# A change to a kernel

A Trainium2 kernel in Tile. Each change is traced through the code before it is run; then its result is given, and at the end why.

## The inputs

From the reference program:

~~~python
D_MODEL = 1024
BATCH = 1
SEQ = 2048
DEPTH = 1
D_MIX = D_MODEL
S5_WIDTH = D_MIX // 4
S5_GROUP = 16
S5_GROUPS = S5_WIDTH // S5_GROUP
S5_STATE = 64
S5_MIN_DECAY = 1e-4
GLA_WIDTH = D_MIX // 2
GLA_HEADS = 4
GLA_DV = GLA_WIDTH // GLA_HEADS
GLA_DK = GLA_DV // 2
GLA_KEY_WIDTH = GLA_HEADS * GLA_DK
GLA_GATE_RANK = 16
GLA_TAU = 16.0
GLA_CHUNK = 64
LRU_WIDTH = D_MIX - S5_WIDTH - GLA_WIDTH
LRU_BLOCKS = 8
LRU_BLOCK = LRU_WIDTH // LRU_BLOCKS
LRU_CONV = 4
LRU_C = 8.0
D_FF = 4 * D_MODEL
DEEPNORM_ALPHA = (2 * DEPTH) ** 0.25
DEEPNORM_BETA = (8 * DEPTH) ** -0.25
LN_EPS = 1e-5
RMS_EPS = 1e-6
SPLIT_SIZES = (S5_WIDTH, GLA_KEY_WIDTH, GLA_KEY_WIDTH, GLA_WIDTH, GLA_WIDTH,
               GLA_GATE_RANK, LRU_WIDTH, LRU_WIDTH)
D_IN = sum(SPLIT_SIZES)
kernel_name = 'hymba_style_s5_gla_rglru_deepnorm'
_first_inputs = setup_inputs
_narrow_inputs = setup_inputs
~~~

The reference program's inputs, by name, type and shape:

~~~text
x: float32 [1, 2048, 1024]
ln_in_g: float32 [1024]
ln_in_b: float32 [1024]
w_in: float32 [1, 1024, 2320]
s5_lambda_re: float32 [1, 16, 64]
s5_lambda_im: float32 [1, 16, 64]
s5_log_dt: float32 [1, 16]
s5_b_re: float32 [1, 16, 64, 16]
s5_b_im: float32 [1, 16, 64, 16]
s5_c_re: float32 [1, 16, 16, 64]
s5_c_im: float32 [1, 16, 16, 64]
s5_d: float32 [1, 256]
s5_w_glu: float32 [1, 256, 256]
gla_w_gate_up: float32 [1, 16, 256]
gla_b_gate: float32 [1, 256]
gla_norm_g: float32 [1, 128]
lru_conv_w: float32 [1, 4, 256]
lru_conv_b: float32 [1, 256]
lru_w_r: float32 [1, 8, 32, 32]
lru_b_r: float32 [1, 256]
lru_w_i: float32 [1, 8, 32, 32]
lru_b_i: float32 [1, 256]
lru_lambda: float32 [1, 256]
w_out: float32 [1, 1024, 1024]
ln1_g: float32 [1, 1024]
ln1_b: float32 [1, 1024]
mlp_w1: float32 [1, 1024, 4096]
mlp_w2: float32 [1, 4096, 1024]
ln2_g: float32 [1, 1024]
ln2_b: float32 [1, 1024]
~~~

## The kernel

This version passes the check below. Parts that the changes do not touch are left out, as marked.

~~~python
import itertools
import math
from contextlib import ExitStack
import concourse.bass as bass
import concourse.tile as tile
from concourse import mybir
from concourse.masks import make_identity
from concourse._compat import with_exitstack
F32 = mybir.dt.float32
F32R = mybir.dt.float32r
I32 = mybir.dt.int32
AF = mybir.ActivationFunctionType
ALU = mybir.AluOpType
P = 128
SEQ = 2048
D = 1024
KD = D // P
# ... lines 18 to 22 left out
BLK = 512
# ... lines 24 to 38 left out
):
# ... lines 40 to 43 left out
    of = out[0]
# ... lines 45 to 47 left out
    w2_v = mlp_w2[0].rearrange("(k p) c -> p k c", p=P)
# ... lines 49 to 63 left out
    G = Counted(nc.gpsimd, 0.15, 450.0)
    def load(dst, src):
        nc.sync.dma_start(dst, src)
    store = load
    def stt(E, o_, a, s, b, op0, op1, tmp=None):
        if E is V:
            V.scalar_tensor_tensor(o_, a, s, b, op0=op0, op1=op1)
        else:
            E.tensor_scalar(o_ if tmp is None else tmp, a, s, None, op0=op0)
            E.tensor_tensor(o_, o_ if tmp is None else tmp, b, op=op1)
    opened = {}
    def open_pool(nm, bufs=1, **kw):
# ... lines 76 to 84 left out
    wp = open_pool("wp", reuse_waits="tile")
# ... lines 86 to 92 left out
    h_d = dram.tile([SEQ, D], F32, name="h_d")
# ... lines 94 to 99 left out
    h1_d = dram.tile([SEQ, D], F32, name="h1_d")
# ... lines 101 to 105 left out
    def ln_gb(pool, g_ap, b_ap, nm):
        g_t = pool.tile([P, D], F32, tag="gb", name=f"g_{nm}", bufs=2)
        b_t = pool.tile([P, D], F32, tag="gb", name=f"b_{nm}", bufs=2)
# ... lines 109 to 111 left out
    def ln_steps(r, gb, nm, npool=0):
        st = smallp.tile([P, 2, 6], F32, tag="lnst", name=f"st_{nm}")
        for c in range(2):
            V.bn_stats(st[:, c, :], r[:, c * 512:(c + 1) * 512])
        yield from ln_apply(r, st, gb, nm, npool)
    def ln_apply(r, st, gb, nm, npool):
# ... lines 118 to 125 left out
        if npool:
            c = slice(D - npool, D)
# ... lines 128 to 130 left out
        if npool < D:
            c = slice(0, D - npool)
# ... lines 133 to 146 left out
    class Unit:
        def __init__(self, shape, srcs, nm, extra):
            self.shape, self.srcs, self.nm, self.extra = shape, srcs, nm, extra
            self.first = len(plan)
            self.last = self.first
# ... lines 152 to 167 left out
    def tick(us, pe, ev=None, pre=(), post=()):
        for u in us:
            u.last = len(plan)
# ... lines 171 to 173 left out
    def mm3(ps, lhs, rhs, first, last, more=False):
        T.matmul(ps, lhs[0], rhs[0], start=first, stop=False, skip_group_check=more)
        T.matmul(ps, lhs[0], rhs[1], start=False, stop=False, skip_group_check=more)
        T.matmul(ps, lhs[1], rhs[0], start=False, stop=last, skip_group_check=more)
    def add_T(col, half, nm, ev, bank=lambda nm: psum("mm", [P, BLK], nm), pre=((), ()), post=((), ())):
        box = {}
        def pe(i):
            if i == 0:
                box["ps"] = bank(f"pz_{nm}")
# ... lines 183 to 201 left out
    def bind(fn, *a):
        return lambda *b: fn(*a, *b)
    stored = {}
    def mix_store(k, tok, src):
        n = src.shape[1]
        store(mix_d[k][:, tok:tok + n], src)
# ... lines 208 to 213 left out
    def exp_acc(dst, src, pool, nm, shape, E):
# ... lines 215 to 222 left out
        yield "next"
# ... lines 224 to 226 left out
        for c in (1.0 / 720.0, 1.0 / 120.0, 1.0 / 24.0, 1.0 / 6.0, 0.5, 1.0):
            stt(E, p, p, c, r, ALU.add, ALU.mult)
            if E is G:
# ... lines 230 to 233 left out
    def lru_loads():
# ... lines 235 to 247 left out
        for wi, w in enumerate((lru_w_r, lru_w_i)):
# ... lines 249 to 323 left out
    def s5_tables(pool):
# ... lines 325 to 339 left out
        G.tensor_scalar(n, n, MAGIC, None, op0=ALU.subtract)
# ... lines 341 to 354 left out
        G.tensor_scalar(cp, cp, 1.0, None, op0=ALU.add)
# ... lines 356 to 361 left out
        yield "next"
# ... lines 363 to 372 left out
        G.tensor_scalar(n, n, 1.0, None, op0=ALU.add)
        yield "next"
# ... lines 375 to 405 left out
        yield "next"
        V.reciprocal(den, den)
        G.tensor_scalar(am1, ar, 1.0, None, op0=ALU.subtract)
# ... lines 409 to 423 left out
        for _ in range(3):
# ... lines 425 to 431 left out
        for lst in (lb, la):
            G.memset(lst[:, :, 0, 0:1], 1.0)
            G.memset(lst[:, :, 1, 0:1], 0.0)
            for i, c in enumerate((cs, sn)):
                if lst is lb:
# ... lines 437 to 442 left out
            while m < 16:
# ... lines 444 to 476 left out
    def s5_operands(pool):
# ... lines 478 to 485 left out
        yield "next"
        load(b_2[0:64], bi_v)
        load(b_2[64:128], br_v)
        yield "next"
        ct_ = pool.tile([P, 2, 2, P], F32, tag="x3", name="s5_cst")
        for hf in range(2):
            for i, (a, b) in enumerate(((s5_c_re, s5_c_im), (s5_c_im, s5_c_re))):
                load(ct_[:, hf, i, 0:64], a[0][8 * hf:8 * hf + 8].rearrange("g c p -> (g c) p"))
                load(ct_[:, hf, i, 64:128], b[0][8 * hf:8 * hf + 8].rearrange("g c p -> (g c) p"))
                yield "next"
        while "s5 powers" not in z:
            yield "next"
# ... lines 498 to 512 left out
        yield "next"
        for i, o_ in enumerate((s5["c1p"], s5["c2p"])):
# ... lines 515 to 518 left out
    def s5_chunks(pool):
# ... lines 520 to 540 left out
        for i in range(1, 8):
            store(s5w_d[16 * i:16 * i + 16, :, 4, 0:16 * i],
                  zero[16 * i:16 * i + 16, 0:16 * i].unsqueeze(1).to_broadcast([16, 16, 16 * i]))
            if i % 3 == 0:
                yield "next"
        for bt in range(8):
# ... lines 547 to 560 left out
            yield "next"
# ... lines 562 to 570 left out
            yield "next"
# ... lines 572 to 580 left out
            late.append(bind(store, toep_d[:, gs], tf))
            late.append(bind(store, s5w_d[:, gs, 0:4], w5))
            yield
        yield "next"
        yield "next"
        for i in range(8):
            store(s5w_d[16 * i:16 * i + 16, :, 4, 16 * i:P], toep_d[:, :, 0:P - 16 * i])
            if i % 4 == 3:
                yield "next"
# ... lines 590 to 592 left out
    late = []
    def wait(*keys):
        while not all(k in z for k in keys):
            yield
            yield
    def lru_work():
        pool = lpool
        pr = lru["p"]
        for sb in range(2):
            for ct in range(2):
                for b in (2 * sb, 2 * sb + 1):
# ... lines 604 to 614 left out
                    pr_, pi_ = (psum(tag, [P, BLK], f"lps_{nm}_{i}") for i, tag in enumerate(("tp", "s5")))
# ... lines 616 to 639 left out
                    late.append(bind(mix_store, 6 + ct, b * BLK, gi))
        z["lru"] = True
    gstate = {0: None, 1: None}
    def gla_unit(i, b, hp, s):
# ... lines 644 to 683 left out
        for _ in range(3):
# ... lines 685 to 705 left out
        for c in range(4):
            states.append(st)
            ns = pool.tile([P, P], F32, tag="g_s", name=f"gs_{nm}_{c}", bufs=6)
            if st is None:
# ... lines 710 to 716 left out
        for c in range(4):
            T.matmul(ov[:, c, :], sc[:, c, :], v[:, 4 * s + c, :], start=True, stop=states[c] is None)
            if states[c] is not None:
# ... lines 720 to 723 left out
        on = pool.tile([P, 4, P], F32, tag="g_x", name=f"on_{nm}")
# ... lines 725 to 727 left out
        G.tensor_tensor(ss, ss, mhalf_c.to_broadcast([P, 4]), op=ALU.pow)
# ... lines 729 to 732 left out
        for _ in range(3):
# ... lines 734 to 741 left out
        for h in range(2):
# ... lines 743 to 745 left out
            late.append(bind(mix_store, 2 + 2 * hp + h, tok, mo[:, h, :]))
# ... lines 747 to 751 left out
    def s5_batch(sb, bt, uk):
# ... lines 753 to 770 left out
        for _ in range(3):
# ... lines 772 to 792 left out
        for _ in range(3):
            yield
        py = psum("s5", [P, 2, P], f"py_{nm}")
# ... lines 796 to 803 left out
        def out_():
            store(y_d[sb * 1024:sb * 1024 + 1024, 32 * bt:32 * bt + 32].rearrange("(k j) c -> k j c", j=8),
                  yk.rearrange("k j g c -> k j (g c)"))
            z["y", sb, bt] = True
        late.append(out_)
    def s5_work():
# ... lines 810 to 813 left out
        while todo or running:
# ... lines 815 to 822 left out
            for g in list(running):
                if next(g, g) is g:
                    running.remove(g)
            if "go" in got:
                g = s5_batch(*todo.pop(0), got["u"])
                next(g)
# ... lines 829 to 831 left out
            for g in running:
                next(g)
# ... lines 834 to 840 left out
    def glu_work():
        yield from wait("s5 ready")
        pool = s5["pool"]
        for sb in range(2):
# ... lines 845 to 848 left out
            for q in range(4):
# ... lines 850 to 870 left out
                for ct in range(2):
                    late.append(bind(mix_store, ct, sb * 1024 + 256 * q, sg[:, ct, :]))
# ... lines 873 to 906 left out
    def ev_v(b, hp, t, ps):
# ... lines 908 to 918 left out
        if t == 3:
            z["v", b, hp] = vt[b, hp]
            if hp == 0:
                active.append(gz_work(b))
# ... lines 923 to 931 left out
    def ev_u(b, t, ps):
# ... lines 933 to 935 left out
        def out_():
            store(u_d[tok:tok + P, :], ur)
            if t == 3 and b % 2 == 1:
                z["u", b // 2] = True
        late.append(out_)
    rows = {}
    def x_load(b, t, pool=None, tag="row"):
        r = (pool or rowp).tile([P, D], F32, tag=tag, name=f"xr_{b}_{t}")
        load(r, xf[b * BLK + t * P:b * BLK + t * P + P, :])
        rows[b, t] = r
    def in_two(gen):
        g = []
        def one(*a):
            g.append(gen(*a))
            next(g[0])
# ... lines 951 to 954 left out
    def x_steps(b, t, npool=0):
        yield from ln_steps(rows[b, t], z["gb_in"], f"in{b}_{t}", npool)
        late.append(lambda: store(h_d[b * BLK + t * P:b * BLK + t * P + P, :], rows[b, t]))
    def h_load(b, t):
        r = rowp.tile([P, D], F32, tag="row", name=f"hr_{b}_{t}")
# ... lines 960 to 963 left out
    def wo_load(dh, k):
        st = rowp.tile([P, 2, BLK], F32, tag="row", name=f"wo_{dh}_{k}")
# ... lines 966 to 971 left out
    def u_tick(col, b, t, **kw):
        add_rows(col, b % 2, t, 256, f"u_{b}_{t}", bind(ev_u, b, t), **kw)
    def v_tick(col, b, hp, t, **kw):
        add_rows(col, b % 2, t, 272 if hp == 0 else 256, f"v{hp}_{b}_{t}", bind(ev_v, b, hp, t), **kw)
    def T_ticks(key, col, b, **kw):
        kind = key[0]
        if kind in ("q", "k"):
            ev = bind(ev_qk, kind, b, key[1], 0.125 if kind == "q" else 1.0)
        elif kind == "r":
            ev = bind(ev_r, b, key[1], key[2])
        elif kind == "lx":
            ev = bind(ev_lx, b, key[1])
        else:
            ev = bind(ev_lg, b, key[1])
# ... lines 986 to 1001 left out
    for sb in range(2):
# ... lines 1003 to 1005 left out
        if sb == 0:
            def norm(i):
                one, two = in_two(x_steps)
                return bind(one, i // 4, i % 4, NP[i // 4]), two
# ... lines 1010 to 1051 left out
        for i, (k_, c) in enumerate(zip(keys, cols)):
# ... lines 1053 to 1055 left out
                    t = 2 * i + j
                    if t < 4:
                        pre[j].append(tr(2, t, 0))
                        post[j].append(tr(2, t, 1, "s5"))
            else:
                for j in range(2):
                    t = 2 * i + j
                    if t < 4:
                        pre[j].append(bind(wo_split, 0, 2 * t))
            T_ticks(k_, c, b1, pre=pre, post=post)
        hooks["end", sb] = len(plan)
    def hook(n, fn, *a):
        plan[n][3].append(bind(fn, *a))
    for t, (nl, pool, tag) in enumerate(((1, 1, "r1"), (2, 0, "row"), (4, 0, "row"), (6, 0, "row"))):
        hook(nl, lambda t=t, pool=pool, tag=tag: x_load(1, t, z["rowx"] if pool else None, tag))
    for t in range(4):
        hook(hooks["swap", 0] - 2 + t, h_load, 2, t)
        hook(hooks["end", 0] - 2 + t, h_load, 3, t)
        hook(hooks["swap", 1] - 2 + t, wo_load, 0, 2 * t)
    accs = {}
    NT = SEQ // P
    def acc_load(i):
        r = z["accp"].tile([P, D], F32, tag="acc", name=f"acc_{i}")
        load(r, h_d[i * P:i * P + P, :])
        accs[i] = r
    mixu = {}
    def mix_unit(i, h):
        if (i, h) not in mixu:
            ks = slice(4 * h, 4 * h + 4)
            u = Unit([4, P], [((ALL, ALL, ALL), mix_d[ks, :, i * P:i * P + P].rearrange("k p t -> p k t"))],
                     f"mx_{i}_{h}", False)
            u.ready = lambda: all(stored.get((k, i // 4)) == BLK for k in range(4 * h, 4 * h + 4))
            mixu[i, h] = u
        return mixu[i, h]
    def out_tile(i, dh):
        box = {}
        def pe(h, un):
            if h == 0:
                box["ps"] = psum("s5" if dh else "mm", [P, BLK], f"po_{i}_{dh}")
            for kk in range(4):
                k = 4 * h + kk
                mm3(box["ps"], (un.tile[:, 0, kk, :], un.tile[:, 1, kk, :]),
                    (act[:, dh, k, 0, :], act[:, dh, k, 1, :]), k == 0, k == KD - 1)
        def ev():
# ... lines 1100 to 1123 stand in the diff
        for i in range(2 * NT):
            g, j = divmod(i, 4)
# ... lines 1126 to 1131 stand in the diff
            for a in range(2):
                for kh in range(2):
                    c = (4 * kh + j) * P
                    T.transpose(tp[:, 2 * a + kh, :], accs[2 * g + a][:, c:c + P], ident)
            yield
            ot = z["tjp"].tile([P, 7, P], F32, tag="tj_o", name=f"tjo_{i}", bufs=2)
            S.activation(ot[:, 0:2], tp[:, 0:2], AF.Copy)
            S.activation(ot[:, 6], tp[:, 3], AF.Copy)
            V.tensor_tensor(ot[:, 5], tp[:, 2], ot[:, 0], op=ALU.subtract)
            V.tensor_tensor(ot[:, 2], ot[:, 6], tp[:, 2], op=ALU.subtract)
            G.tensor_tensor(ot[:, 3], ot[:, 6], ot[:, 5], op=ALU.subtract)
            G.tensor_tensor(ot[:, 4], ot[:, 1], ot[:, 3], op=ALU.subtract)
            late.append(bind(lambda g, j, ot: store(
# ... lines 1145 to 1150 stand in the diff
    first_tick = {}
    order = [(i, dh) for dh in range(2) for i in range(3)]
    order += [(i, dh) for i in range(3, NT - 3) for dh in range(2)]
    order += [(i, dh) for dh in range(2) for i in range(NT - 3, NT)]
    for i, dh in order:
        first_tick.setdefault(i, len(plan))
        out_tile(i, dh)
    o1 = len(plan)
    OGLA = o0 + 32
    for t in range(4):
        hook(o0 - 2 + 2 * t, wo_load, 1, 2 * t)
        hook(o0 + 2 * t, wo_split, 1, 2 * t)
    for i in range(NT):
        hook(max(o0, first_tick[i] - 3) if i < 8 else max(OGLA, first_tick[i] - 4), acc_load, i)
    hook(o0 + 1, set_gb, "gb1", ln1_g[0], ln1_b[0], "ln1")
    ORDER = ("p1", "p2", "p7", "p6", "p3", "p4", "p5")
    INDEX = {"p1": 0, "p2": 1, "p7": 2, "p6": 3, "p4": 4, "p5": 5, "p3": 6}
    COPY = AF.Copy
    def raw_tile(shape, nm):
        return z["rawp"].tile(shape, F32, tag="raw", name=nm, bufs=2)
    def split(dst_hi, dst_lo, src):
        S.activation(dst_hi, src, COPY)
        V.tensor_tensor(dst_lo, src, f(dst_hi), op=ALU.subtract)
    sm_at = [0, 0]
    sm_slots = []
    def sm_tile(shape, nm, p3=False):
        if p3:
            while len(sm_slots) < 9:
                sm_slots.append(free.pop(0))
            pool, tag = sm_slots[7 + sm_at[1] % 2]
            sm_at[1] += 1
            return pool.tile(shape, F32R, tag=tag, name=nm, bufs=1)
        n = sm_at[0] % 7
        sm_at[0] += 1
        if n < 3:
            return rowp.tile(shape, F32R, tag="row", name=nm)
        while len(sm_slots) < n + 1:
            sm_slots.append(free.pop(0) if len(sm_slots) > 2 else None)
        pool, tag = sm_slots[n]
        return pool.tile(shape, F32R, tag=tag, name=nm, bufs=1)
    cp_at = [0, None]
    def cp_tile():
        n = cp_at[0]
        if n % 2 == 0:
            cp_at[1] = z["accp"].tile([P, 2, BLK], F32, tag="acc", name=f"cp_{n}")
        cp_at[0] += 1
        return cp_at[1][:, n % 2]
    pu_at = [0]
    def pu_tile(nm):
        n = pu_at[0] % 3
        pu_at[0] += 1
        return wst.tile([P, BLK], F32, tag=f"st{n}", name=nm, bufs=1)
    def run(groups, tasks):
        last = None
        prev = None
        n = 0
        def products(g, p):
            i = INDEX[p]
            if p == "p1":
                g.bank["a"] = z["ps2"].tile([P, BLK], F32, tag="a", name=f"pa_{g.nm}", bufs=3)
            elif p == "p2":
                g.bank["b"] = z["ps2"].tile([P, BLK], F32, tag="b", name=f"pb_{g.nm}", bufs=2)
            elif p == "p7":
                g.bank["c"] = z["ps2"].tile([P, BLK], F32, tag="c", name=f"pc_{g.nm}", bufs=2)
            ps = g.bank["b" if p == "p2" else "c" if p in ("p7", "p4") else "a"]
            terms = g.terms(i)
            for k, (lhs, rhs) in enumerate(terms):
                mm3(ps, lhs, rhs, k == 0 and p in ("p1", "p2", "p7"), k == len(terms) - 1,
                    p not in ("p1", "p2", "p7"))
        def evac():
            nonlocal last
# ... lines 1222 to 1235 stand in the diff
            prev = g
        evac()
        products(prev, "p3")
        prev.evac("p3")
        for k in sorted(tasks):
            for e in tasks[k]:
                e()
        tasks.clear()
    tasks = {}
    def task(n, fn, *a):
        tasks.setdefault(n, []).append(bind(fn, *a))
    rings = {0: [None] * 7, 1: [None] * 7}
    def ring_place(sb, i):
        if i == 6:
            return [z["ringl"].tile([P, 2, 2, BLK], F32R, tag=f"r6{hf}", name=f"ring_{sb}_{i}_{hf}") for hf in range(2)]
        if i >= 2:
            s = i - 2
            t = act[:, s // 2, 4 * (s % 2):4 * (s % 2) + 4]
        else:
            t = z["ringr"].tile([P, 4, 2, BLK], F32R, tag=f"r{i}", name=f"ring_{sb}_{i}")
        return [t[:, 0:2], t[:, 2:4]]
    def ring_load(sb, i):
        rings[sb][i] = ring_place(sb, i)
        for hf, rt in enumerate(rings[sb][i]):
            load(f(rt[:, :, 1, :]), rop_d[sb, i, 2 * hf:2 * hf + 2].rearrange("k p c -> p k c"))
    def ring_split(sb, i, hf):
        rt = rings[sb][i][hf]
        split(rt[:, :, 0, :], rt[:, :, 1, :], f(rt[:, :, 1, :]))
    class Step:
        def __init__(self, n):
            self.n, self.sb, self.c = n, n // 16, n % 16
            self.nm = f"s{n}"
            self.bank, self.op, self.out = {}, [None] * 7, {}
        def load(self):
            self.raw = raw_tile([P, KD, 2, P], f"w1_{self.nm}")
            load(self.raw, w1_v[:, :, 256 * self.c:256 * self.c + 256].rearrange("p k (i c) -> p k i c", i=2))
            r = self.raw
            self.a = {"11": r[:, 0:4, 0], "12": r[:, 4:8, 0], "21": r[:, 0:4, 1], "22": r[:, 4:8, 1]}
        def sum(self, which):
            a = self.a
            if which == 1:
                a["s1"] = z["sump"].tile([P, 4, P], F32, tag="s1", name=f"s1_{self.nm}")
                G.tensor_tensor(a["s1"], a["21"], a["22"], op=ALU.add)
            elif which == 3:
                a["s3"] = a["21"]
                G.tensor_tensor(a["s3"], a["11"], a["21"], op=ALU.subtract)
            elif which == 2:
                a["s2"] = z["sump"].tile([P, 4, P], F32, tag="s2", name=f"s2_{self.nm}")
                G.tensor_tensor(a["s2"], a["s1"], a["11"], op=ALU.subtract)
            else:
                a["s4"] = a["12"]
                G.tensor_tensor(a["s4"], a["12"], a["s2"], op=ALU.subtract)
# ... lines 1288 to 1297 left out
        def keep(self, i, nm):
            store(hid_d[self.sb, self.c, i], self.out[nm])
        def copy(self, nm, ps):
            self.out[nm] = t = pu_tile(f"{nm}_{self.nm}")
            S.activation(t, ps, COPY)
        def add(self, i, nm, ps, other):
            t = self.tile(nm)
            V.tensor_tensor(t, ps, self.out[other], op=ALU.add)
            V.scalar_tensor_tensor(t, t, 0.0, t, op0=ALU.max, op1=ALU.mult)
            self.keep(i, nm)
        def evac(self, p):
            bank = self.bank
            if p == "p1":
                self.copy("p1", bank["a"])
            elif p == "p2":
                self.add(0, "c11", bank["b"], "p1")
            elif p == "p7":
                self.copy("p7", bank["c"])
            elif p == "p6":
                self.copy("u2", bank["a"])
            elif p == "p4":
                self.add(1, "c21", bank["c"], "u2")
            elif p == "p5":
                self.add(4, "c22", bank["a"], "p7")
            else:
                t = self.tile("c12")
                S.activation(t, bank["a"], AF.Relu)
                S.activation(t, t, AF.Square)
        def hsum(self, which):
            o = self.out
            if which == 1:
                G.tensor_tensor(self.tile("s1"), o["c12"], o["c22"], op=ALU.add)
                self.keep(5, "s1")
            elif which == 3:
                o["s3"] = o["c12"]
                G.tensor_tensor(o["s3"], o["c11"], o["c12"], op=ALU.subtract)
                self.keep(2, "s3")
            elif which == 2:
                G.tensor_tensor(self.tile("s2"), o["s1"], o["c11"], op=ALU.subtract)
                self.keep(3, "s2")
            else:
                G.tensor_tensor(self.tile("s4"), o["c21"], o["s2"], op=ALU.subtract)
                self.keep(6, "s4")
    steps = [Step(n) for n in range(32)]
    hook(OGLA + 2, steps[0].load)
    for k, w in enumerate((1, 3, 2, 4)):
        hook(OGLA + 6 + 2 * k, steps[0].sum, w) if w != 4 else hook(OGLA + 18, steps[0].sum, w)
    for i in range(3):
        hook(OGLA + 12 + 2 * i, steps[0].split, i)
    hook(OGLA + 10, steps[1].load)
    for i in (2, 3):
        hook(o1 - 6 + (i - 2), ring_load, 0, i)
        for hf in range(2):
            hook(o1 - 3 + (i - 2), ring_split, 0, i, hf)
    def early_ring():
        for i in range(2):
            ring_load(0, i)
            yield
            yield
            yield
            yield
            for hf in range(2):
                ring_split(0, i, hf)
                yield
    def tail():
        n = 0
        while ("tj", 7) not in z:
            step()
            yield
        close_pool("tjp")
# ... lines 1368 to 1374 stand in the diff
        yield
    tail_gen = tail()
    def tail_step():
        next(tail_gen, None)
# ... lines 1379 to 1385 stand in the diff
        task(k, steps[0].split, i)
    for k, i in ((2, 4), (4, 5)):
        for hf in range(2):
            task(k, ring_split, 0, i, hf)
    for n in range(31):
        m = steps[n + 1]
        b = 7 * n
        if n:
            task(max(5, b - 7), m.load)
        o = 2 if n == 0 else 0
        for w, k in ((1, 0), (3, 0), (2, 1)):
            task(b + max(k, o), m.sum, w)
        for i, k in ((0, 0), (1, 1)):
            task(b + max(k, o), m.split, i)
        task(b + max(2, o), m.sum, 4)
        for i, k in ((2, 2), (3, 3), (4, 4), (5, 6), (6, 6)):
# ... lines 1402 to 1408 stand in the diff
        for hf in range(2):
            task(7 * 15 + k + 5, ring_split, 1, i, hf)
    M0 = 7 * 32
# ... lines 1412 to 1429 stand in the diff
                                                       name=f"t{which}_{self.c}_{j}", bufs=2 if own else 1)
                if which == 3:
                    G.tensor_tensor(b["t3", j], b["22", j], b["12", j], op=ALU.subtract)
                elif which == 1:
                    b["t1", j] = b["12", j]
                    G.tensor_tensor(b["t1", j], b["12", j], b["11", j], op=ALU.subtract)
                elif which == 2:
                    G.tensor_tensor(b["t2", j], b["22", j], b["t1", j], op=ALU.subtract)
                else:
                    b["t4", j] = b["21", j]
                    G.tensor_tensor(b["t4", j], b["21", j], b["t2", j], op=ALU.subtract)
        def split(self, i):
            nm = ("11", "21", "t3", "t2", "t4", "t1", "22")[i]
            if i == 6:
                t = z["ringl"].tile([P, 2, 2, BLK], F32R, tag="r60", name=f"w2o_{self.c}_6")
            else:
                h = (6 * self.c + (i if self.c else (2, 0, 1, 3, 4, 5).index(i))) % 8
                t = act[:, h // 4, 2 * (h % 4):2 * (h % 4) + 2]
            self.op[i] = t
            for j in range(2):
                split(t[:, j, 0], t[:, j, 1], self.b[nm, j])
    chunks = [Chunk(c) for c in range(8)]
    class Acc:
        def __init__(self, g):
            self.g = g
        def load(self):
            g = self.g
            if g < 4:
                if g % 2 == 0:
                    z["ra", g // 2] = z["ringr"].tile([P, 4, D], F32, tag=f"r{g // 2}", name=f"accq_{g}")
                t = z["ra", g // 2]
                self.r = [t[:, 2 * (g % 2) + i] for i in range(2)]
            elif g < 7:
                self.r = [z["accp"].tile([P, D], F32, tag="acc", name=f"accq_{g}_{i}") for i in range(2)]
            else:
                t = z["ringl"].tile([P, 2, D], F32, tag="r61", name=f"accq_{g}")
                self.r = [t[:, i] for i in range(2)]
            for i in range(2):
                tok = 256 * g + P * i
                load(self.r[i], h1_d[tok:tok + P, :])
        def scale(self):
            for r in self.r:
                S.activation(r, r, COPY, scale=ALPHA)
# ... lines 1473 to 1486 left out
            V.scalar_tensor_tensor(rs[:, 2:3], mv[:, 0:1], -1.0, rs[:, 1:2], op0=ALU.mult, op1=ALU.mult)
        def ln_apply(self, i):
            r, rs = self.r[i], z["rs2", self.g, i]
            g_t, b_t = z["gb2"]
            tok = 256 * self.g + P * i
            S.activation(r, r, AF.Identity, scale=rs[:, 1:2], bias=rs[:, 2:3])
            V.tensor_tensor(r, r, g_t, op=ALU.mult)
            for c in range(2):
                cs = slice(512 * c, 512 * c + 512)
                (V if c else G).tensor_tensor(r[:, cs], r[:, cs], b_t[:, cs], op=ALU.add)
                store(of[tok:tok + P, cs], r[:, cs])
    acc = [Acc(g) for g in range(8)]
    class Part:
        def __init__(self, n):
            self.n = n
            self.ch, self.acc = chunks[n // 8], acc[n % 8]
            self.nm = f"m{n}"
            self.bank, self.op = {}, [None] * 4
        def load(self, i):
            no = 1 if i == 3 else 2
            t = self.op[i] = sm_tile([P, 2, no, 2, P], f"ho_{self.nm}_{i}", i == 3)
            sb, tt = divmod(self.n % 8, 4)
            ops, tk = slice(2 * i, 2 * i + no), slice(tt * P, tt * P + P)
            for j in range(2):
                load(f(t[:, 1, :, j, :]), hid_d[sb, 2 * self.ch.c + j, ops, :, tk].rearrange("o p c -> p o c"))
        def split(self, i):
            t = self.op[i]
            split(t[:, 0], t[:, 1], f(t[:, 1]))
        def terms(self, i):
            o, r = self.op[i // 2], self.ch.op[i]
            return [((o[:, 0, i % 2, j], o[:, 1, i % 2, j]), (r[:, j, 0], r[:, j, 1])) for j in range(2)]
        def copy(self, ps, nm):
            t = pu_tile(f"{nm}_{self.nm}")
            S.activation(t, ps, COPY)
            return t
        def add(self, nm, E, src):
            d = self.acc.at(nm)
            E.tensor_tensor(d, d, src, op=ALU.add)
        def evac(self, p):
            bank = self.bank
            if p == "p1":
                self.p1 = self.copy(bank["a"], "p1")
            elif p == "p2":
# ... lines 1530 to 1548 stand in the diff
    task(M0 + 6, chunks[0].split, 6)
    task(M0 + 6, acc[7].load)
    for g, k in ((0, 2 - 7), (1, 4 - 7), (2, 0), (3, 2), (4, 13), (5, 15), (6, 17)):
        task(M0 + k, acc[g].load)
    for g in range(8):
        task(M0 + max(0, 7 * g - 4) if g < 4 else M0 + 7 * g - 5, acc[g].scale)
    for i, k in ((0, 0), (1, 2), (2, 3), (3, 5)):
        task(L0 + k, parts[0].load, i)
    for i, k in ((0, 4), (1, 5), (2, 7), (3, 13)):
        task(L0 + k, parts[0].split, i)
    for i, k in ((0, 3), (1, 5), (2, 7), (3, 12)):
        task(L0 + k, parts[1].load, i)
    for n in range(1, 64):
        b = M0 + 7 * (n - 1)
        for i, k in ((0, 1), (1, 2), (2, 4), (3, 9)):
            task(b + k, parts[n].split, i)
        if n + 1 < 64:
            for i, k in ((0, 2), (1, 4), (2, 6), (3, 12)):
                task(b + k, parts[n + 1].load, i)
    for c in range(7):
        ch = chunks[c + 1]
# ... lines 1570 to 1576 stand in the diff
        for i, k in ((0, 27), (1, 30)) + late_splits:
            task(b + k, ch.split, i)
    task(M0 + 56 * 7 + 6, chunks[7].split, 6)
    def gb2():
        t = raw_tile([P, 2, D], "gb2")
        z["gb2"] = t[:, 0], t[:, 1]
        for i, ap in enumerate((ln2_g[0], ln2_b[0])):
            load(t[:, i], ap.partition_broadcast(P))
# ... lines 1585 to 1593 stand in the diff
        nc.vector.memset(cst[:, i:i + 1], v)
    one_c, mhalf_c = (cst[:, i:i + 1] for i in range(2))
    for nm, shp in (("rho", [P, 16]), ("carry", [P, 16]), ("apr", [P, 16, 9]), ("api", [P, 16, 9]),
                    ("fr", [P, 16]), ("fi", [P, 16])):
        s5[nm] = const.tile(shp, F32, name=f"s5{nm}")
    slots = []
    for i in range(6):
        slots.append((wp, f"w{i}"))
    free = list(slots)
    st_free = [(wst, f"st{i}") for i in range(3)]
    NSTART = hooks["startup"]
    active = []
    gen2 = []
    gen3 = []
    after = []
    at = {"tick": -1, "dma": 0, "split": 0, "gla": 0, "gla_at": -99, "gla_n": 0}
    gla_order = [(2 * sb + i, hp, s) for sb in range(2) for hp in range(2) for i in range(2) for s in range(2)]
    def stage_weights(n, upto, limit=None):
        while at["split"] < len(units):
            u = units[at["split"]]
            pump_dma()
            if u.first > upto or limit is not None and V.cost > limit:
                break
            if u.extra:
                pool, tag = z["wpx"], f"x{at['split']}"
            else:
                if not free:
                    assert u.first > n, f"no place for {u.nm}"
                    break
                u.slot = free.pop(0)
                pool, tag = u.slot
            lo_eng = G if at["split"] < 8 and at["split"] % 2 else V
            st = u.st
            u.tile = pool.tile([P, 2] + u.shape, F32R, tag=tag, name=f"w_{u.nm}", bufs=1)
            S.activation(u.tile[:, 0], st, AF.Copy)
            lo_eng.tensor_tensor(u.tile[:, 1], st, f(u.tile[:, 0]), op=ALU.subtract)
            at["split"] += 1
            if u.st_slot is not None:
                st_free.append(u.st_slot)
        pump_dma()
    def pump_dma():
        while st_free and at["dma"] < len(units):
            u = units[at["dma"]]
            if u.ready is not None and not u.ready():
# ... lines 1638 to 1645 left out
    def step():
        for g in list(active):
            if next(g, g) is g:
                if active.index(g) < at["gla_n"]:
                    at["gla_n"] -= 1
                active.remove(g)
    def drain(*keys):
        while not all(k_ in z for k_ in keys):
            step()
            step()
            for e in late:
                e()
            late.clear()
    def drain3(*key):
        while key not in z:
            if next(gen3[0], gen3) is gen3:
                gen3.pop(0)
    def filler_work():
# ... lines 1664 to 1667 left out
        yield "next"
        yield from lru_params()
        opn = s5_operands(pool)
        for t in range(8):
# ... lines 1672 to 1675 left out
            yield next(opn, None)
# ... lines 1677 to 1680 left out
        while "s5 tables" not in z:
            yield "next"
# ... lines 1683 to 1688 left out
        yield "next"
        z["s5 ready"] = True
    with tc.manual_schedule():
        gpool = open_pool("glap", side="right", reuse_waits="tile")
        gbin = open_pool("gbin")
        z["wpx"] = open_pool("wpx")
        z["rowx"] = open_pool("rowx")
        x_load(0, 0)
        z["gb_in"] = ln_gb(gbin, ln_in_g, ln_in_b, "in")
        make_identity(nc, ident)
        stu = z["rowx"].tile([P, KD, 256], F32, tag="su", name="st_u")
        for hf in range(2):
            load(stu[:, 4 * hf:4 * hf + 4], w_in_v[:, 4 * hf:4 * hf + 4, C_U:C_U + 256])
        x_load(0, 1)
        for i in range(4):
            units[i].st = stu[:, 2 * i:2 * i + 2]
        at["dma"] = 4
        pump_dma()
        x_load(0, 2)
        x_load(0, 3, z["rowx"], "r0")
        gla_params()
        pend = []
        filler = None
        loads = itertools.chain(gla_loads(), s5_loads(), lru_loads())
        for n, (us, pe, ev, pre, post) in enumerate(plan):
            V.cost = 0.0
            G.cost = 0.0
            at["tick"] = n
            for e in pend:
                e()
            pend = []
            if n == NSTART:
                close_pool("rowx")
                close_pool("wpx")
                lpool = open_pool("lrup", side="right", reuse_waits="tile")
                for _ in loads:
                    pass
                filler = filler_work()
                gen2.append(s5_tables(open_pool("s5tab", side="right", reuse_waits="tile")))
                active.append(lru_work())
                active.append(s5_work())
                active.append(glu_work())
            if n == hooks["op", 0]:
                drain("lru", "s5", "glu")
                close_pool("s5p")
                close_pool("lrup")
                z["gbp"] = open_pool("gbp", reuse_waits="tile")
# ... lines 1736 to 1742 stand in the diff
                close_pool("glap")
                close_pool("const")
                z["rawp"] = open_pool("rawp", side="right", reuse_waits="tile")
                z["sump"] = open_pool("sump", side="right", reuse_waits="tile")
                z["accp"] = open_pool("accp2", bufs=6, side="right", reuse_waits="tile")
                z["tj bank"] = lambda i, shp, nm: psum("gla" if i % 2 else "tp", shp, nm)
            if "ringr" not in z and ("tj", 3) in z and n > OGLA:
                close_pool("accp")
                z["ringr"] = open_pool("ringr", side="right", reuse_waits="tile")
                active.append(early_ring())
            if at["gla"] < 16 and n - at["gla_at"] >= GLA_PERIOD:
                b, hp, s = gla_order[at["gla"]]
                if all(k_ in z for k_ in (("q", b, hp), ("k", b, hp), ("v", b, hp), ("gz", b))):
                    active.insert(at["gla_n"], gla_unit(at["gla"], b, hp, s))
                    at["gla_n"] += 1
                    at["gla"] += 1
                    at["gla_at"] = n
            for e in pre:
                e()
            lates, late[:] = late[:], []
            step()
            stage_weights(n, n)
            stage_weights(n, n + 3)
            while filler is not None and V.cost < BUDGET:
                res = next(filler, filler)
                if res is filler:
                    filler = None
                if res == "next":
                    break
            while gen3 and V.cost < BUDGET:
                if next(gen3[0], gen3) is gen3:
                    gen3.pop(0)
            if n > 1:
                next(loads, None)
            while gen2 and G.cost < POOL_BUDGET:
                res = next(gen2[0], gen2)
                if res is gen2:
                    gen2.pop(0)
                if res == "next":
                    break
            pe()
            for e in post + after:
                e()
            after.clear()
# ... lines 1787 to 1789 left out
            if ev is not None:
                pend.append(ev)
            for u in us:
                if u.last == n and u.slot is not None:
# ... lines 1794 to 1800 left out
        z["tj bank"] = lambda i, shp, nm: z["ps2"].tile(shp, F32, tag="t", name=nm, bufs=1)
# ... lines 1802 to 1810 left out
def kernel(**inputs):
# ... lines 1812 to 1822 left out
    for i, (shape, dtype) in enumerate(_OUTS):
# ... lines 1824 to 1830 left out
~~~

## The check

Each version is built for the chip and then run in the instruction-level simulator with its race detector on. The run must end, and the outputs must be finite and agree with the reference within bounds. A version can fail by a data race, a semaphore race, a deadlock, NaN or inf, wrong values, a read of memory that it has not written, or a refusal by the build. The simulator fills memory that was never written with NaN and refuses most reads of bytes that still belong to an earlier tile. Tile gives a tile its slot at its first write; tiles of one tag take their slots in the order in which the code first writes them, while other ready work may be reordered; a deadlock over slots is found when the kernel is built.

## Change 1, to the kernel above

~~~diff
--- before.py
+++ after.py
@@ -1100,24 +1100,20 @@
             r = accs[i][:, dh * BLK:dh * BLK + BLK]
             V.scalar_tensor_tensor(r, r, ALPHA, box["ps"], op0=ALU.mult, op1=ALU.add)
             if dh:
-                z["acc", i] = True
+                active.append(ln1_work(i))
         for h in range(2):
             un = mix_unit(i, h)
             tick([un], bind(pe, h, un), ev if h else None)
-    def ln1_work():
-        for i in range(NT):
-            while ("acc", i) not in z:
-                yield
-            g = ln_steps(accs[i], z["gb1"], f"ln1_{i}", 384)
-            next(g)
-            yield
-            yield
-            yield
-            for _ in g:
-                yield
-            late.append(bind(lambda i: store(h1_d[i * P:i * P + P, :], accs[i]), i))
-            yield
-            z["row", i] = True
+    def ln1_work(i):
+        g = ln_steps(accs[i], z["gb1"], f"ln1_{i}", 384)
+        next(g)
+        yield
+        yield
+        yield
+        for _ in g:
+            yield
+        late.append(bind(lambda i: store(h1_d[i * P:i * P + P, :], accs[i]), i))
+        z["row", i] = True
     def set_gb(key, g_ap, b_ap, nm):
         z[key] = ln_gb(z["gbp"], g_ap, b_ap, nm)
     def tj_work():
@@ -1126,6 +1122,8 @@
             while ("row", 2 * g + 1) not in z:
                 yield
             if j == 0:
+                while ("row", 2 * g) not in z:
+                    yield
                 yield
                 yield
             tp = z["tj bank"](i, [P, 4, P], f"tjp_{i}")
@@ -1145,6 +1143,7 @@
                 rop_d[g // 4, :, j, :, (g % 4) * P:(g % 4) * P + P].rearrange("o p c -> p o c"), ot), g, j, ot))
             if j == 3:
                 late.append(bind(z.__setitem__, ("tj", g), True))
+            yield
             yield
     o0 = len(plan)
     hooks["op", 0] = o0
@@ -1222,14 +1221,15 @@
             if last is not None:
                 last[0].evac(last[1])
             last = None
-        for g in groups:
+        for at_, g in enumerate(groups):
             for p in ORDER:
-                who = prev if p == "p3" else g
-                if who is not None:
-                    products(who, p)
-                evac()
-                if who is not None:
-                    last = who, p
+                who = [g] if p != "p3" else groups[:2] if at_ == 2 else groups[at_ - 1:at_] if at_ > 2 else []
+                for w in who:
+                    products(w, p)
+                    evac()
+                    last = w, p
+                if not who:
+                    evac()
                 for e in tasks.pop(n, ()):
                     e()
                 n += 1
@@ -1368,7 +1368,7 @@
         close_pool("gbp")
         z["ringl"] = open_pool("ringl", reuse_waits="tile")
         ring_load(0, 6)
-        for _ in range(4):
+        for _ in range(6):
             yield
         for hf in range(2):
             ring_split(0, 6, hf)
@@ -1379,7 +1379,7 @@
         lates, late[:] = late[:], []
         for e in lates:
             e()
-    for n in range(11):
+    for n in range(18):
         task(n, tail_step)
         task(n, tail_step)
     for k, i in ((0, 3), (0, 4), (2, 5), (4, 6)):
@@ -1402,7 +1402,7 @@
             task(b + max(k, o), m.split, i)
     for n in range(32):
         s = 7 * n + 7
-        for w, k in ((1, 5), (3, 6), (2, 6), (4, 7)):
+        for w, k in ((1, 12), (3, 12), (2, 13), (4, 13)) if n == 0 else ((1, 5), (3, 6), (2, 6), (4, 7)):
             task(s + k, steps[n].hsum, w)
     for i, k in enumerate((0, 1, 2, 3, 5, 6, 11)):
         task(7 * 15 + k, ring_load, 1, i)
@@ -1412,18 +1412,16 @@
     class Chunk:
         def __init__(self, c):
             self.c = c
-            self.op = [None] * 7
-        def load(self):
-            self.b = {}
-            for j in range(2):
-                r = raw_tile([P, 2, D], f"w2_{self.c}_{j}")
-                k = 4 * self.c + 2 * j
-                load(r, w2_v[:, k:k + 2, :])
-                self.b.update({("11", j): r[:, 0, 0:512], ("12", j): r[:, 0, 512:D],
-                               ("21", j): r[:, 1, 0:512], ("22", j): r[:, 1, 512:D]})
-        def sum(self, which):
+            self.op, self.b = [None] * 7, {}
+        def load(self, j):
+            r = raw_tile([P, 2, D], f"w2_{self.c}_{j}")
+            k = 4 * self.c + 2 * j
+            load(r, w2_v[:, k:k + 2, :])
+            self.b.update({("11", j): r[:, 0, 0:512], ("12", j): r[:, 0, 512:D],
+                           ("21", j): r[:, 1, 0:512], ("22", j): r[:, 1, 512:D]})
+        def sum(self, which, js=(0, 1)):
             b = self.b
-            for j in range(2):
+            for j in js:
                 if which in (2, 3):
                     own = which == 2 and self.c
                     b[f"t{which}", j] = z["sump"].tile([P, 512], F32, tag="hx" if own else f"s{j + 1}",
@@ -1530,19 +1528,24 @@
                 self.add("c11", V, bank["b"])
                 self.add("c11", G, self.p1)
             elif p == "p7":
-                self.add("c22", G, self.copy(bank["c"], "p7"))
+                self.p7 = self.copy(bank["c"], "p7")
             elif p == "p6":
-                self.add("c21", G, self.copy(bank["a"], "u2"))
+                self.u2 = self.copy(bank["a"], "u2")
             elif p == "p4":
                 self.add("c21", V, bank["c"])
+                self.add("c21", G, self.u2)
             elif p == "p5":
                 self.add("c22", V, bank["a"])
+                self.add("c22", G, self.p7)
             else:
                 self.add("c12", V, bank["a"])
     parts = [Part(n) for n in range(64)]
     L0 = 7 * 31
-    task(L0, chunks[0].load)
-    for k, w in ((2, 3), (3, 1), (4, 2), (6, 4)):
+    task(L0 - 5, chunks[0].load, 0)
+    task(L0, chunks[0].load, 1)
+    for k, w, j in ((0, 3, 0), (1, 1, 0), (2, 3, 1), (3, 1, 1)):
+        task(L0 + k, chunks[0].sum, w, (j,))
+    for k, w in ((4, 2), (6, 4)):
         task(L0 + k, chunks[0].sum, w)
     for k, i in ((3, 2), (3, 0), (5, 1), (6, 3), (7, 5), (8, 4)):
         task(L0 + k, chunks[0].split, i)
@@ -1570,7 +1573,8 @@
         b = M0 + 56 * c
         if c:
             task(b + 6, chunks[c].split, 6)
-        task(b + 9, ch.load)
+        for j in range(2):
+            task(b + 9, ch.load, j)
         for k, w in ((15, 3), (22, 1), (33, 2), (40, 4)):
             task(b + k, ch.sum, w)
         late_splits = ((2, 50), (3, 51), (4, 53), (5, 54)) if c else ((3, 50), (4, 51), (2, 52), (5, 54))
@@ -1585,9 +1589,9 @@
     task(M0 + 56 * 7 + 8, gb2)
     for g in range(8):
         n = M0 + 7 * (56 + g)
-        for i, k in ((0, 13), (1, 14)):
+        for i, k in ((1, 10), (0, 13)):
             task(n + k, acc[g].ln, i)
-            task(n + k + 2 + i, acc[g].ln_apply, i)
+            task(n + k + 2, acc[g].ln_apply, i)
     cst = keep.tile([P, 8], F32, name="cst")
     ident = keep.tile([P, P], F32, name="ident")
     for i, v in enumerate((1.0, -0.5)):
@@ -1736,7 +1740,6 @@
                 z["tjp"] = open_pool("tjp", reuse_waits="tile")
                 z["accp"] = open_pool("accp", bufs=6, reuse_waits="tile")
                 z["tj bank"] = lambda i, shp, nm: psum("tp", shp, nm)
-                active.append(ln1_work())
                 active.append(tj_work())
             if n == OGLA:
                 drain(*[("gla", i) for i in range(16)])
~~~

### Trace

1. The hunks in order.
 - `out_tile` and `ln1_work`: one generator per row tile instead of one serial generator. Touches tag `acc`, the LN statistics, `z["row", i]` and the `h1_d` store.
 - `tj_work`: also waits for row `2*g`, and adds one yield per `i`. Touches the transpose bank and `tj_o` (bufs=2).
 - `run`: `p3` of groups 0 and 1 both move to `at_ == 2`. Touches PSUM tags `a`, `b`, `c` and the operands of index 6.
 - `tail`: six yields instead of four, and 18 task slots instead of 11.
 - `hsum` of step 0: 7 slots later. Touches `c11`, `c12`, `c22`, `c21`.
 - `Chunk.load` and `Chunk.sum`: per `j`, with the first half loaded at `L0 - 5`. Touches tag `raw` (bufs=2) and `sump`.
 - `Part.evac`: `p7` and `u2` are added later, from `pu_tile` slots.
 - Last LN: order and offsets of `ln` and `ln_apply`.
 - Removal of the early `active.append(ln1_work())`.

2. `ln1_work(i)`. The `ev` of `dh == 1` does the residual add, then appends the generator. `pend` runs before `step()`, so the statistics follow the add in code. Tile 0 has dh=1 ticks o0+6 and o0+7, so it starts at o0+8. Tile 1 starts at o0+10, tile 3 at o0+16 and tile 12 at o0+52. `late.append(bind(..., i))` fixes `i`. `z["row", i]` is set before the store is emitted, but the transposes and the store both only read `accs[i]`. Tile orders the transposes after the LN writes through the tile accesses. No read loses its producer.

3. `tj_work`. Both rows are tested before j == 0, and that guards against the two generators finishing in another order. The cadence is transpose, evacuation one step later, next transpose after three steps, where it was two. A group of four now takes 14 steps instead of 10. Does an `acc` slot come round too soon? `acc_load` 6 falls at o0+21. The yields of `ln_apply` and the bufs of the psum helper are in lines left out, so the exact lag cannot be formed. For the first group the parallel LN gains less than the extra yields cost. Open, with no finding.

4. `run`, first trips. Slot n = 7*at_ + position, and `p3` is position 4. For at_ 0 and 1, `who` is `[]` and `if not who: evac()` still evacuates `p6`. At at_ 2, n = 18: products(g0,p3); evac of (g2,p6); products(g1,p3); evac of (g0,p3); last = (g1,p3). At n = 19 `p4` of g2 follows and g1's `p3` is evacuated. At at_ 3, `groups[2:3]` is g2. The last group's `p3` is still issued after the loop through `prev`. Every group gets exactly one `p3`.

5. PSUM. `a` has bufs=3. Bank `a` of g0, g1 and g2 is first written at n = 0, 7 and 14. All three live at n = 18, and g3 asks at n = 21, after g0's evacuation. The banks are a 3 + b 2 + c 2 + t 1 = 8, the Trainium skill's eight per partition. `start=True` occurs only on p1, p2 and p7, each into a fresh bank, so no open group loses its bits.

6. Ring operand 6. g0's `p3` was at n = 11 with tail slots 0..10. It is now at n = 18 with tail slots 0..17, so up to 36 tail steps come before it. Whether `("tj", 7)` arrives in time depends on the unprinted yields of `ln_apply`.

7. The weight operand of g0's `p3` is now read seven slots later. Who takes its place? `INDEX["p3"] = 6`, so the operand is `op[6]`, written by `steps[m].split(6)`. Step 0: `(4, 6)`, slot 4. Step 1 (n = 0): `b + max(6, 2)` = 6. Step 2 (n = 1): 7 + 6 = 13. Step 3: 20. In the earlier code `p3` ran at 11, 18 and 25 for steps 0, 1 and 2. Step 2's write at 13 came after step 0's read at 11, so two places sufficed exactly.

8. Which places are they? The body of `Step.split` is left out, but `sm_tile` is printed. Its `p3=True` branch gives `sm_slots[7 + sm_at[1] % 2]`, two slots with bufs=1. The six weight slots `w0..w5` become sm slots 3..8, so no seventh remains. The ordinary seven-way rotation with seven operands per step would give step 2's `op[6]` (slot 13) the place of step 1's, still unread until 18 in the passing code. That is not workable, so the printed numbers point to the two-place branch.

9. Under the new `run`, step 0's `op[6]` is in place 7 and step 1's in place 8. Step 2 first writes place 7 at n = 13, while step 0's `p3` reads it only at n = 18. No hunk moves that split or adds a place. Tile makes the first write wait for the release, which depends on the matmuls at n = 18.

10. Does the machine get past it? The write is `S.activation(dst_hi, src, COPY)` on the scalar queue, which is strict FIFO by the Trainium skill's PSUM page. Behind it stands g2's `p1` copy (product at 14, evacuation at 15). On TensorE, g2's `p6` at n = 17 accumulates into the same bank `a`, so it must wait until that copy has read it. TensorE's matmuls start and finish in program order, so g0's `p3` at n = 18 stands behind `p6`. Hence the split waits for p3(g0), p3(g0) stands behind p6(g2), p6(g2) waits for the p1 copy, and that copy stands behind the split. The circle is closed, and `tc.manual_schedule()` keeps the code order.

11. Outputs of step 0. `hsum` now runs at 7 + 12 = 19 and 20. `c12` of g0 is evacuated inside slot 18, before them. `c11` of step 0 is read at 19 and 20, while step 2's `c11` is written at 16. In the old code the last read was slot 13 or 14. Two places under that tag would make a second circle through V, but `tile()` is left out, so its count is unknown.

12. `Chunk`. At `L0 - 5` = 212 the raw place of step 30 is free, since its last split is at 203 + 6 = 209. The second half at 217 follows step 31's last split at 216. Sums (3, j 0) at L0 and (3, j 1) at L0+2 follow their loads. `self.b` is filled by key without a reset, and each load writes its own keys before use.

13. `Part`. The `pu_tile` rotation is p1, p7, u2. p7 is read at the p5 evacuation, in the next part's first slot. The next copy into its place comes later, so Tile orders a G read before an S write and no circle arises. DVE and GpSimd touch `c22` and `c21` in tile order, and G reads only SBUF copies.

14. The last LN. i=1 goes at 10 with apply at 12, and i=0 at 13 with apply at 15. Each apply comes after its own `ln`. The accumulations of p3 for the last groups end by slot 11 of their row. Row 1's readiness at 10 depends on `at`, which is left out.

15. Weighing. Banks, ring timing and chunk loads close on printed numbers or stay open for unprinted lines. The circle over the `op[6]` places is met at n = 13 on every schedule, if `Step.split` uses the two-place branch, which the slot counts support. The forecast is a slot deadlock found at build. The remaining doubt is the unprinted body of `Step.split`.

Verdict before the run: it deadlocks (chance of passing: 27 in 100).

### Result

The version deadlocked.

~~~text
DeadlockException: Deadlock detected!
Tile w1o_s2_6_8870 (needed by I-8871, InstActivation from kernel.py::1171) is waiting for a slot of tag 'w2' of pool 'wp' (bufs=1); all of that tag's slots are held by w1o_s0_6_8646.
If the tiles on a line above must be live at the same time, raise bufs= for their tag or give some of them another tag.
  line 1829, in kernel: with _tile.TileContext(nc) as tc:
~~~

## Trying a fix

Steps 8 to 10 found this fault. w1o_s2_6_8870, first written by I-8871 in step 2's split at n = 13, wants slot w2 of wp, held by w1o_s0_6_8646 until p3 at n = 18. That split, and step 4's raw load behind it, must move there.

~~~diff
--- before.py
+++ after.py
@@ -1392,5 +1392,5 @@
         b = 7 * n
         if n:
-            task(max(5, b - 7), m.load)
+            task(18 if n == 3 else max(5, b - 7), m.load)
         o = 2 if n == 0 else 0
         for w, k in ((1, 0), (3, 0), (2, 1)):
@@ -1399,5 +1399,5 @@
             task(b + max(k, o), m.split, i)
         task(b + max(2, o), m.sum, 4)
-        for i, k in ((2, 2), (3, 3), (4, 4), (5, 6), (6, 6)):
+        for i, k in ((2, 2), (3, 3), (4, 4), (5, 6), (6, 11 if n == 1 else 6)):
             task(b + max(k, o), m.split, i)
     for n in range(32):
~~~

At n = 18 the split is emitted after step 0's p3, and step 4's load is registered after it, so raw tag waits point backwards. Step 3's split at 20 follows step 1's p3 at 18, and step 2's own p3 comes at 25. The remaining risk is c11: step 2 writes it at 16, before step 0's last read at 20. Two places there could close a circle if the ring's index 6 splits come after 16. Chance of passing: 64 in 100.

The patched version deadlocked.

~~~text
DeadlockException: Deadlock detected!
Tile cp_12_9033 (needed by I-9034, InstTensorTensor from kernel.py::61) is waiting for a slot of tag 'acc' of pool 'accp2' (bufs=6); all of that tag's slots are held by cp_0_8573, cp_10_9009, cp_2_8709, cp_4_8863, cp_6_8929, cp_8_9002.
If the tiles on a line above must be live at the same time, raise bufs= for their tag or give some of them another tag.
  line 1829, in kernel: with _tile.TileContext(nc) as tc:
~~~

### A second try, on top of the first

The first fault is gone, and one it hid now shows. Counting tiles from `cp_tile`, two halves each, matches the message: cp_0 is step 0's c11 and c21, cp_2 its c22 and step 1's c11, cp_4 step 1's c21 and c22, cp_6 step 2's c11 and step 0's c12, cp_8 step 1's c12 and step 0's s1, cp_10 step 1's s1 and step 2's c21. I-9034 is likely step 0's s2 at n = 20. It needs cp_12 while reading c11 in cp_0, and the other five are still read later too. Delaying step 0's `hsum` set this off. Six slots suffice once step 0 needs two halves fewer: s2 may overwrite c11 and s4 overwrite c21, both already stored and read nowhere later, as `s3` overwrites c12.

~~~diff
--- before.py
+++ after.py
@@ -1334,8 +1334,10 @@
                 self.keep(2, "s3")
             elif which == 2:
-                G.tensor_tensor(self.tile("s2"), o["s1"], o["c11"], op=ALU.subtract)
+                o["s2"] = self.tile("s2") if self.n else o["c11"]
+                G.tensor_tensor(o["s2"], o["s1"], o["c11"], op=ALU.subtract)
                 self.keep(3, "s2")
             else:
-                G.tensor_tensor(self.tile("s4"), o["c21"], o["s2"], op=ALU.subtract)
+                o["s4"] = self.tile("s4") if self.n else o["c21"]
+                G.tensor_tensor(o["s4"], o["c21"], o["s2"], op=ALU.subtract)
                 self.keep(6, "s4")
     steps = [Step(n) for n in range(32)]
~~~

At n = 20 step 0's last two sums and their stores end cp_0 before step 1's s2 opens cp_12. At 21 cp_2 is free for cp_14, and later openings find cp_4 and cp_8 free. Two halves fewer keep the parity, so from step 1's s2 on the pairs are those of the passing kernel. Tile orders the overwrites after the stores. What remains is a fault further on, in the second layer or the last LN. Chance of passing: 80 in 100.

The patched version passed the check.

The run confirms the two patches together, in the simulator and not on a chip. They cure both deadlocks and keep the later p3. The load hunk was not tested alone, so "must move there" is not shown for the load. For the split the message shows only that it cannot stay at 13 with that slot. The load gives up lead, three slots before its sums instead of seven. "Two places there" is false: c11 lies under `acc`, bufs=6. The count guesses at the left-out `tile`. Raising `bufs=6` of `accp2` was not tried.

## Why change 1 failed

The deciding rule comes from the stated check: a tile takes its slot at first write, and tiles of one tag are first written in code order. Under `tc.manual_schedule()` a first write placed before the last read of the slot's holder waits on code that stands behind it. Before the change p3 of group 0 at 11 preceded the split at 13.

The second fault has a related rule. A sum's new output needs a slot before the sum runs, so it must not depend on a slot that its own input keeps. A pair of halves gives its slot back only after the last use of both. Before the change step 0's sums at 12 to 14 ended its outputs' lives in time.

On a chip. The build stops while the instructions are being ordered, so no program exists and nothing reaches a chip.

The trace in hindsight. The forecast was right. Steps 7 to 10 decided it: write at 13, read at 18, one shared place. Step 8 inferred the two-place branch because `Step.split` is left out; the message's shared 'w2' for steps 0 and 2 bears it out.

Step 11 looked at the right outputs, but its second circle is not there in the form it gave. The patched version still reads step 0's `c11` at 19 and 20, after step 2's write at 16, and passes. What the later `hsum` ran into was the shortage of `acc` slots at n = 20.

Step 14 is false: "end by slot 11 of their row". The p3 product is at 11 and its add is evacuated in slot 12, or after the loop for the last group.

The open doubt of step 3 stands in lines that the patched version keeps, and it passes. So does that of step 6, with group 0's p3 still at 18 after up to 36 tail steps.

Step 1's "7 slots later" for the `hsum` of step 0 holds only for hsum 1 (5 to 12) and 2 (6 to 13); hsum 3 (6 to 12) and 4 (7 to 13) move by 6. Its "`p3` of groups 0 and 1 both move" is false too: group 1's p3 was already at slot 18, as step 7 has it, and only group 0's moves.

To carry over. When a change delays a tile's last read in a hand-ordered schedule, recompute the slot of the next first write that needs the same place, and if it now comes before the read and the read waits for code that stands behind that write, move that write too or give the tag another place. Then count the live tiles of every pool whose tiles the delay keeps longer.
